# A change to a kernel

A Trainium2 kernel in Tile. Each change is traced through the code before it is run; then its result is given, and at the end why.

## The reference

~~~python
import jax, jax.numpy as jnp
from jax import lax
import numpy as np
D_MODEL = 1024
BATCH = 1
SEQ = 512
DEPTH = 2
MIX_WIDTH = D_MODEL
CONV_WIDTH = MIX_WIDTH // 2
ATT_WIDTH = MIX_WIDTH - CONV_WIDTH
HEAD_DIM = 64
N_ATT_HEADS = ATT_WIDTH // HEAD_DIM
N_CONV_GROUPS = CONV_WIDTH // HEAD_DIM
CONV_K = 3
N_MEM = 256
N_XHEADS = 4
XHEAD_DIM = D_MODEL // N_XHEADS
D_FF = 2816
Q_BLOCK = 128
EPS = 1e-6
IN_COLS = 3 * CONV_WIDTH + 3 * ATT_WIDTH + N_ATT_HEADS
SPLITS = [CONV_WIDTH, 2 * CONV_WIDTH, 3 * CONV_WIDTH,
          3 * CONV_WIDTH + ATT_WIDTH, 3 * CONV_WIDTH + 2 * ATT_WIDTH,
          3 * CONV_WIDTH + 3 * ATT_WIDTH]
kernel_name = "hybrid_conv_fox_macaron_memxattn"
def rmsnorm(x, g):
    xf = x.astype(jnp.float32)
    y = xf * lax.rsqrt(jnp.mean(xf * xf, axis=-1, keepdims=True) + EPS)
    return (y * g.astype(jnp.float32)).astype(x.dtype)
def swiglu(h, w_gu, w_down):
    gate, up = jnp.split(h @ w_gu, 2, axis=-1)
    return (jax.nn.silu(gate) * up) @ w_down
def causal_depthwise_conv(u, w):
    kern = w[:, None, :].astype(u.dtype)
    return lax.conv_general_dilated(
        u, kern, window_strides=(1,), padding=[(CONV_K - 1, 0)],
        dimension_numbers=('NWC', 'WIO', 'NWC'), feature_group_count=u.shape[-1])
def forgetting_attention(q, k, v, log_f):
    B, S, H, Dh = q.shape
    nb = S // Q_BLOCK
    scale = Dh ** -0.5
    c = jnp.cumsum(log_f, axis=1).transpose(0, 2, 1)
    qb = q.reshape(B, nb, Q_BLOCK, H, Dh).transpose(1, 0, 3, 2, 4)
    cqb = c.reshape(B, H, nb, Q_BLOCK).transpose(2, 0, 1, 3)
    kpos = jnp.arange(S)
    def block(args):
        i, q_i, cq_i = args
        s = jnp.einsum('bhqd,bkhd->bhqk', q_i, k,
                       preferred_element_type=jnp.float32) * scale
        s = s + cq_i[..., None] - c[:, :, None, :]
        qpos = i * Q_BLOCK + jnp.arange(Q_BLOCK)
        mask = kpos[None, :] <= qpos[:, None]
        s = jnp.where(mask, s, -jnp.inf)
        p = jax.nn.softmax(s, axis=-1)
        return jnp.einsum('bhqk,bkhd->bqhd', p.astype(v.dtype), v)
    out = lax.map(block, (jnp.arange(nb), qb, cqb))
    return out.transpose(1, 0, 2, 3, 4).reshape(B, S, H * Dh)
def memory_cross_attention(h, m, w_q, w_kv, w_o):
    B, S, _ = h.shape
    M = m.shape[1]
    q = (h @ w_q).reshape(B, S, N_XHEADS, XHEAD_DIM)
    k, v = jnp.split(m @ w_kv, 2, axis=-1)
    k = k.reshape(B, M, N_XHEADS, XHEAD_DIM)
    v = v.reshape(B, M, N_XHEADS, XHEAD_DIM)
    s = jnp.einsum('bshd,bmhd->bhsm', q, k,
                   preferred_element_type=jnp.float32) * (XHEAD_DIM ** -0.5)
    p = jax.nn.softmax(s, axis=-1)
    o = jnp.einsum('bhsm,bmhd->bshd', p.astype(v.dtype), v).reshape(B, S, D_MODEL)
    return o @ w_o
def setup_inputs(seed: int = 0) -> dict:
    key = jax.random.key(seed)
    ks = jax.random.split(key, 24)
    f32 = jnp.float32
    def w(k, shape, fan_in):
        return jax.random.normal(k, shape, f32) * (fan_in ** -0.5)
    def gain(k, shape):
        return 1.0 + 0.1 * jax.random.normal(k, shape, f32)
    return {
        "x": jax.random.normal(ks[0], (BATCH, SEQ, D_MODEL), f32),
        "mem": jax.random.normal(ks[1], (BATCH, N_MEM, D_MODEL), f32),
        "g_ffn1": gain(ks[2], (DEPTH, D_MODEL)),
        "w_ffn1_gu": w(ks[3], (DEPTH, D_MODEL, 2 * D_FF), D_MODEL),
        "w_ffn1_down": w(ks[4], (DEPTH, D_FF, D_MODEL), D_FF),
        "g_mix": gain(ks[5], (DEPTH, D_MODEL)),
        "w_mix_in": w(ks[6], (DEPTH, D_MODEL, IN_COLS), D_MODEL),
        "w_conv": w(ks[7], (DEPTH, CONV_K, CONV_WIDTH), CONV_K),
        "b_f": 2.0 + 0.5 * jax.random.normal(ks[8], (DEPTH, N_ATT_HEADS), f32),
        "g_conv_out": gain(ks[9], (DEPTH, CONV_WIDTH)),
        "g_att_out": gain(ks[10], (DEPTH, ATT_WIDTH)),
        "w_mix_out": w(ks[11], (DEPTH, MIX_WIDTH, D_MODEL), MIX_WIDTH),
        "g_xattn": gain(ks[12], (DEPTH, D_MODEL)),
        "g_mem": gain(ks[13], (DEPTH, D_MODEL)),
        "w_xq": w(ks[14], (DEPTH, D_MODEL, D_MODEL), D_MODEL),
        "w_xkv": w(ks[15], (DEPTH, D_MODEL, 2 * D_MODEL), D_MODEL),
        "w_xo": w(ks[16], (DEPTH, D_MODEL, D_MODEL), D_MODEL),
        "g_ffn2": gain(ks[17], (DEPTH, D_MODEL)),
        "w_ffn2_gu": w(ks[18], (DEPTH, D_MODEL, 2 * D_FF), D_MODEL),
        "w_ffn2_down": w(ks[19], (DEPTH, D_FF, D_MODEL), D_FF),
        "g_final": gain(ks[20], (D_MODEL,)),
    }
def reference(x, mem, g_ffn1, w_ffn1_gu, w_ffn1_down, g_mix, w_mix_in, w_conv, b_f,
              g_conv_out, g_att_out, w_mix_out, g_xattn, g_mem, w_xq, w_xkv, w_xo,
              g_ffn2, w_ffn2_gu, w_ffn2_down, g_final):
    B, S, _ = x.shape
    for l in range(DEPTH):
        x = x + 0.5 * swiglu(rmsnorm(x, g_ffn1[l]), w_ffn1_gu[l], w_ffn1_down[l])
        h = rmsnorm(x, g_mix[l])
        z = h @ w_mix_in[l]
        zb, zc, zv, zq, zk, zval, zf = jnp.split(z, SPLITS, axis=-1)
        y_conv = zb * causal_depthwise_conv(zc * zv, w_conv[l])
        log_f = jax.nn.log_sigmoid((zf + b_f[l]).astype(jnp.float32))
        q = zq.reshape(B, S, N_ATT_HEADS, HEAD_DIM)
        k = zk.reshape(B, S, N_ATT_HEADS, HEAD_DIM)
        v = zval.reshape(B, S, N_ATT_HEADS, HEAD_DIM)
        y_att = forgetting_attention(q, k, v, log_f)
        y = jnp.concatenate([rmsnorm(y_conv, g_conv_out[l]),
                             rmsnorm(y_att, g_att_out[l])], axis=-1)
        x = x + y @ w_mix_out[l]
        x = x + memory_cross_attention(rmsnorm(x, g_xattn[l]), rmsnorm(mem, g_mem[l]),
                                       w_xq[l], w_xkv[l], w_xo[l])
        x = x + 0.5 * swiglu(rmsnorm(x, g_ffn2[l]), w_ffn2_gu[l], w_ffn2_down[l])
    return rmsnorm(x, g_final)
_drawn_inputs = setup_inputs
def setup_inputs(seed=0):
    import zlib
    import numpy as np
    out = dict(_drawn_inputs(seed))
    spreads = {}
    factors = {'g_xattn': 5.229, 'g_mem': 3.328}
    for name, (base, spread) in spreads.items():
        noise = np.random.default_rng([zlib.crc32(name.encode()), seed]).standard_normal(out[name].shape)
        drawn = base * np.exp(spread * noise) if base else spread * noise
        out[name] = __import__('jax').numpy.asarray(drawn.astype(out[name].dtype))
    for name, factor in factors.items():
        out[name] = (out[name] * factor).astype(out[name].dtype)
    return out
~~~

## The kernel

This version passes the check below. Parts that the changes do not touch are left out, as marked.

~~~python
from contextlib import ExitStack
import concourse.bass as bass
import concourse.tile as tile
from concourse import mybir
from concourse._compat import with_exitstack
F32 = mybir.dt.float32
F32R = mybir.dt.float32r
AF = mybir.ActivationFunctionType
ALU = mybir.AluOpType
AX = mybir.AxisListType
PSUM = bass.MemoryType.PSUM
P = 128
D = 1024
S = 512
NM = 256
DEPTH = 2
DFF = 2816
KD = D // P
CW = 512
NT = S // P
NH = 8
NXH = 4
EPS = 1e-6
CHUNKS = (256, 512, 512, 512, 512, 512)
C_ID, C_ONE, C_MASK, C_COEF = 0, 128, 256, 768
N_COEF = 12
N_CONST = C_COEF + N_COEF
BIG_BUFS = 12
UNIT_BUFS = 3
AHEAD = 2
T_BUFS = 56
class Weights:
    def __init__(self, nc, big_pool, unit_pool):
        self.nc, self.big_pool, self.unit_pool = nc, big_pool, unit_pool
        self.raws, self.units, self.limits = [], [], []
        self.loaded = self.freed = self.split = self.taken = 0
        self.tiles, self.ready = {}, {}
        self.limit, self.slow = 0, 0
    def big(self, shape, dt=F32):
        return self.big_pool.tile(
            list(shape), dt, name="big", tag="big", padded_shape=[P, 1024 // shape[2] , shape[2]]
        )
    def raw(self, w, k0, nk, *cols):
        limit = self.limit
        if self.slow:
            self.slow -= 1
            limit = min(limit, self.limits[-1])
        self.limits.append(limit)
        self.raws.append((w, k0, nk, cols))
        return len(self.raws) - 1
    def unit(self, r, pre=None, after=None):
        self.units.append((r, pre, after or (lambda: self.free(r))))
    def block(self, w, k0, nk, *cols):
        self.unit(self.raw(w, k0, nk, *cols))
    def quads(self, w, c0, n):
        r, tmp = {}, {}
        def raw(q, h):
            r[q, h] = self.raw(w, 2 * h + (4 if q[0] == "2" else 0), 2, (c0 + (DFF if q[1] == "2" else 0), n))
        def tt(out, a, b, op):
            self.nc.vector.tensor_tensor(out=out, in0=a, in1=b, op=op)
            return out
        def block(q, h):
            return self.tiles[r[q, h]]
        def keep():
            pass
        def t3(h):
            tmp[h] = self.big((P, 2, n))
            return tt(tmp[h], block("22", h), block("12", h), ALU.subtract)
        def t2(h):
            return tt(tmp[h], tmp[h], block("11", h), ALU.add)
        def t1(h):
            return tt(block("11", h), block("12", h), block("11", h), ALU.subtract)
        def t4(h):
            return tt(block("21", h), block("21", h), tmp.pop(h), ALU.subtract)
        def freeing(*qs):
            return lambda: [self.free(r[q]) for q in qs]
        def product(i):
            for h in range(2):
                if i == 1:
                    raw("11", h)
                    self.unit(r["11", h], None, keep)
                elif i == 7:
                    raw("22", h)
                    raw("12", h)
                    self.unit(None, lambda h=h: t3(h), keep)
                elif i == 2:
                    raw("21", h)
                    self.unit(r["21", h], None, keep)
                elif i == 6:
                    self.unit(None, lambda h=h: t2(h), keep)
                elif i == 5:
                    self.unit(None, lambda h=h: t1(h), freeing(("11", h), ("12", h)))
                elif i == 4:
                    self.unit(None, lambda h=h: t4(h), freeing(("21", h)))
                else:
                    self.unit(r["22", h], None, freeing(("22", h)))
        return product
    def free(self, r):
        del self.tiles[r]
        self.freed += 1
        self.load()
    def load(self, most=None):
        while self.loaded < len(self.raws) and self.loaded - self.freed < self.limits[self.loaded]:
            if most is not None and self.loaded >= most:
                break
            w, k0, nk, cols = self.raws[self.loaded]
            t = self.big((P, nk, sum(n for _, n in cols)))
            at = 0
            for c0, n in cols:
                self.nc.sync.dma_start(
                    out=t[:, :, at : at + n],
                    in_=w[k0 * P : (k0 + nk) * P, c0 : c0 + n].rearrange("(k p) c -> p k c", p=P),
                )
                at += n
            self.tiles[self.loaded] = t
            self.loaded += 1
    def prefetch(self, n=AHEAD):
        while self.split < len(self.units) and self.split < self.taken + n:
            r, pre, after = self.units[self.split]
            src = pre() if pre else self.tiles[r]
            hi, lo = (
                self.unit_pool.tile(list(src.shape), F32R, name=e, tag=e, padded_shape=[P, 1024 // src.shape[2], src.shape[2]])
                for e in ("whi", "wlo")
            )
            self.nc.scalar.copy(out=hi, in_=src)
            self.nc.vector.tensor_tensor(out=lo, in0=src, in1=hi.bitcast(F32), op=ALU.subtract)
            self.ready[self.split] = (hi, lo)
            self.split += 1
            after()
    def take(self):
        self.prefetch(1)
        u = self.ready.pop(self.taken)
        self.taken += 1
        self.prefetch()
        return u
@with_exitstack
def trunk(ctx, tc, a, consts, out):
    nc = tc.nc
    cpool = ctx.enter_context(tc.tile_pool(name="cpool", bufs=1))
    big_pool = ctx.enter_context(tc.tile_pool(name="big", bufs=BIG_BUFS))
    unit_pool = ctx.enter_context(tc.tile_pool(name="unit", bufs=UNIT_BUFS))
    tpool = ctx.enter_context(tc.tile_pool(name="t", bufs=T_BUFS))
    spool = ctx.enter_context(tc.tile_pool(name="small", bufs=8))
    pspool = ctx.enter_context(tc.tile_pool(name="ps", bufs=8, space=PSUM))
    def T(dt=F32, shape=(P, 512)):
        return tpool.tile(list(shape), dt, name="t", tag="t")
    def SM(n):
        return spool.tile([P, n], F32, name="s", tag="s", padded_shape=[P, 8])
    def PS():
        return pspool.tile([P, 512], F32, name="ps", tag="ps")
    mm = nc.tensor.matmul
    def mm3(ps, lhs, rhs, first, last):
        pairs = ((lhs[0], rhs[0]), (lhs[0], rhs[1]), (lhs[1], rhs[0]))
        for i, (x, y) in enumerate(pairs):
            mm(ps, x, y, start=first and i == 0, stop=last and i == 2)
    def split(src, shape=(P, 512), n=None):
        hi, lo = T(F32R, shape), T(F32R, shape)
        h, l = (hi, lo) if n is None else (hi[:, :n], lo[:, :n])
        nc.scalar.copy(out=h, in_=src)
        nc.vector.tensor_tensor(out=l, in0=src, in1=h.bitcast(F32), op=ALU.subtract)
        return hi, lo
    def split_scaled(src, col, shape=(P, 512), hi=None, lo=None):
        if hi is None:
            hi, lo = T(F32R, shape), T(F32R, shape)
        nc.scalar.activation(out=hi, in_=src, func=AF.Copy, scale=col)
        nc.vector.scalar_tensor_tensor(
            out=lo, in0=src, scalar=col, in1=hi.bitcast(F32), op0=ALU.mult, op1=ALU.subtract
        )
        return hi, lo
    cst = cpool.tile([P, N_CONST], F32, name="cst")
    nc.sync.dma_start(out=cst[:, :C_MASK], in_=consts[:, :C_MASK])
    ident = cst[:, C_ID : C_ID + P]
    ones = cst[:, C_ONE : C_ONE + P]
    def coef(i, n=1):
        return cst[:, C_COEF + i : C_COEF + i + n]
    names = ("g_ffn1", "g_mix", "g_xattn", "g_mem", "g_ffn2")
    grow = cpool.tile([P, P], F32, name="grow")
    gcol = cpool.tile([P, P], F32, name="gcol")
    grow1 = cpool.tile([16, P], F32, name="grow1")
    nc.scalar.dma_start(out=grow1, in_=a["g_ffn1"].rearrange("l (j p) -> (l j) p", p=P))
    bf_row = cpool.tile([1, DEPTH * NH], F32, name="bf_row")
    def load_small():
        for i, n in enumerate(names):
            if i:
                nc.scalar.dma_start(
                    out=grow[16 * i : 16 * i + 16, :], in_=a[n].rearrange("l (j p) -> (l j) p", p=P)
                )
        nc.scalar.dma_start(out=grow[80:88, :], in_=a["g_final"].rearrange("(j p) -> j p", p=P))
        nc.scalar.dma_start(
            out=grow[88:96, :], in_=a["g_conv_out"].rearrange("l (j p) -> (l j) p", p=P)
        )
        nc.scalar.dma_start(
            out=grow[96:104, :], in_=a["g_att_out"].rearrange("l (j p) -> (l j) p", p=P)
        )
        nc.scalar.dma_start(
            out=grow[104:128, :], in_=a["w_conv"].rearrange("l k (j p) -> (l k j) p", p=P)
        )
        nc.scalar.dma_start(out=bf_row, in_=a["b_f"].rearrange("(o l) h -> o (l h)", o=1))
        nc.scalar.dma_start(out=cst[:, C_MASK:], in_=consts[:, C_MASK:])
    xin = {}
    def load_x(h):
        for u in range(2):
            both = big_pool.tile([P, 2, 512], F32, name="big", tag="big")
            nc.sync.dma_start(
                out=both,
                in_=a["x"][0, u * 256 : (u + 1) * 256, h * 512 : (h + 1) * 512].rearrange(
                    "(t p) c -> p t c", p=P
                ),
            )
            for t in range(2):
                xin[2 * u + t, h] = both[:, t, :]
    load_x(0)
    W = Weights(nc, big_pool, unit_pool)
    for l in range(DEPTH):
        for which in (1, 2):
            gu, dn = a[f"w_ffn{which}_gu"][l], a[f"w_ffn{which}_down"][l]
            if which == 2:
                w_in, w_out = a["w_mix_in"][l], a["w_mix_out"][l]
                W.limit = 4
                for k in range(4):
                    W.block(w_in, 2 * k, 2, (2560, 512))
# ... lines 222 to 227 left out
                for c in range(2):
                    for k in range(4):
                        W.block(a["w_xkv"][l], 2 * k, 2, (D + 512 * c, 512))
                W.limit = BIG_BUFS - 4
                for n in ("w_xq", "w_xo"):
                    for c in range(KD):
                        W.block(a[n][l], 0, KD, (P * c, P))
                W.slow = 10
            W.limit = BIG_BUFS - 2
            product = {}
            for op, c, i in ffn_plan():
                c0 = sum(CHUNKS[:c])
                if op == "plain":
                    W.block(gu, 2 * i, 2, (c0, 256), (DFF + c0, 256))
                elif op == "product":
                    if c not in product:
                        product[c] = W.quads(gu, c0, CHUNKS[c])
                    product[c](i)
                elif op == "down":
                    W.block(dn, c0 // P, CHUNKS[c] // P, (256 * i, 256))
    W.load(2)
    load_x(1)
    W.load()
    gps = PS()
    nc.tensor.transpose(gps[:, :16], grow1, ident[:16, :16])
    nc.vector.tensor_copy(out=gcol[:, :16], in_=gps[:, :16])
    def small():
        ps = PS()
        nc.tensor.transpose(ps[:, :P], grow, ident)
        nc.vector.tensor_copy(out=gcol[:, 16:], in_=ps[:, 16:P])
        for l in range(DEPTH):
            for q in range(8):
                nc.vector.tensor_copy(
                    out=bf_rep[:, l, q], in_=bf_v[:, l, :].unsqueeze(2).broadcast_to([1, NH, 2])
                )
        for l in range(DEPTH):
            mm(
                ps[:, P + l : P + l + 1], bf_rep[:, l].rearrange("o q h d -> o (q h d)"),
                ones[0:1, 0:1], start=True, stop=True,
            )
        nc.vector.tensor_copy(out=bf_col, in_=ps[:, P : P + DEPTH])
    def gain(n, l, j):
        return gcol[:, 16 * names.index(n) + 8 * l + j :][:, :1]
    def col(i):
        return gcol[:, i : i + 1]
    bf_rep = cpool.tile([1, DEPTH, 8, NH, 2], F32, name="bf_rep")
    bf_v = bf_row.rearrange("o (l h) -> o l h", l=DEPTH)
    bf_col = cpool.tile([P, DEPTH], F32, name="bf_col")
    mhalf = cpool.tile([P, NT], F32, name="mhalf")
    nc.vector.memset(mhalf, -0.5)
    class Norm:
        def __init__(self, width):
            self.width, self.acc = width, None
        def add(self, src):
            sq = T()
            nc.scalar.activation(out=sq, in_=src, func=AF.Square)
            if self.acc is None:
                self.acc = sq
            else:
                nc.vector.tensor_add(out=self.acc, in0=self.acc, in1=sq)
        def column(self):
            ps = PS()
            for t in range(NT):
                nc.tensor.transpose(
                    ps[:, t * P : (t + 1) * P], self.acc[:, t * P : (t + 1) * P], ident
                )
            v = SM(NT)
            nc.vector.tensor_reduce(
                out=v, in_=ps.rearrange("p (t f) -> p t f", t=NT), axis=AX.X, op=ALU.add
            )
            nc.vector.tensor_scalar(
                out=v, in0=v, scalar1=1.0 / self.width, scalar2=EPS, op0=ALU.mult, op1=ALU.add
            )
            self.r = SM(NT)
            nc.gpsimd.tensor_tensor(out=self.r, in0=v, in1=mhalf, op=ALU.pow)
            self.acc = None
        def spread(self):
            ps = PS()
            for t in range(NT):
                nc.tensor.transpose(
                    ps[:, t * P : (t + 1) * P], self.r[:, t : t + 1].broadcast_to([P, P]), ident
                )
            self.rb = T()
            nc.scalar.copy(out=self.rb, in_=ps)
    class Normed:
        def __init__(self, g):
            self.g, self.norm, self.h = g, Norm(D), [None] * KD
        def add(self, j):
            self.h[j] = split_scaled(x[j], self.g(j))
            self.norm.add(x[j])
    def normed(n, l):
        return Normed(lambda j: gain(n, l, j))
    def project(ps, w, h, c0=0, ks=None, nk=KD, first=None, last=None, n=512):
        ks = range(nk) if ks is None else ks
        for k in ks:
            mm3(
                ps[:, :n], [u[:, k, c0 : c0 + P] for u in w], [u[:, :n] for u in h[k]],
                first=(k == 0) if first is None else first and k == ks[0],
                last=(k == nk - 1) if last is None else last and k == ks[-1],
            )
    class FfnNormed:
        def __init__(self, g):
            self.g, self.norm = g, Norm(D)
            self.f, self.h, self.s, self.made = {}, {}, {}, {}
        def add(self, j):
            f = self.f[j] = T()
            nc.scalar.activation(out=f, in_=x[j], func=AF.Copy, scale=self.g(j))
            self.h[j] = split(f)
            self.norm.add(x[j])
        def part(self, i, k):
            if i in (1, 2, 4):
                half = slice(256, 512) if i == 4 else slice(0, 256)
                return [e[:, half] for e in self.h[k if i == 1 else k + 4]]
            return [e[:, k % 2, :] for e in self.made[i, k // 2]]
        def prepare(self, i):
            for k in range(4):
                a, b = self.f[k], self.f.get(k + 4)
                if i == 7:
                    s = self.s[k] = T()
                    o = s[:, :256]
                    nc.vector.tensor_sub(out=o, in0=a[:, :256], in1=a[:, 256:])
                elif i == 6:
                    s = self.s[k]
                    o = s[:, 256:]
                    nc.vector.tensor_add(out=s[:, :256], in0=a[:, 256:], in1=b[:, 256:])
                    nc.vector.tensor_sub(out=o, in0=s[:, :256], in1=a[:, :256])
                elif i == 5:
                    o = self.s[k][:, :256]
                else:
                    o = self.s.pop(k)[:, 256:]
                    nc.vector.tensor_sub(out=o, in0=b[:, :256], in1=o)
                    del self.f[k], self.f[k + 4]
                if k % 2 == 0:
                    self.made[i, k // 2] = T(F32R, (P, 2, 256)), T(F32R, (P, 2, 256))
                hi, lo = self.part(i, k)
                nc.scalar.copy(out=hi, in_=o)
                nc.vector.tensor_tensor(out=lo, in0=o, in1=hi.bitcast(F32), op=ALU.subtract)
    def ffn_normed(n, l):
        return FfnNormed(lambda j: gain(n, l, j))
    def swiglu_half(n, after, early=None):
        s, act, turned, banks = {}, {}, {}, []
        def product(c, i):
            m = CHUNKS[c]
            bank = [PS()[:, :m] for _ in range(2)]
            for h in range(2):
                w = W.take()
                for k in range(2):
                    for e in range(2):
                        mm3(
                            bank[e], [z[:, e * P : (e + 1) * P] for z in n.part(i, 2 * h + k)],
                            [z[:, k, :] for z in w], h == k == 0, h == k == 1,
                        )
            if c == 1 and i == 1:
                n.prepare(3)
            r = n.norm.r
            for e in range(2):
                ps = bank[e]
                if i in (1, 7):
                    s[i, e] = T()[:, :m]
                    nc.scalar.copy(out=s[i, e], in_=ps)
                elif i == 2:
                    act[c, e] = g = T()[:, :m]
                    nc.vector.tensor_add(out=g, in0=ps, in1=s[1, e])
                    nc.scalar.activation(out=g, in_=g, func=AF.Silu, scale=r[:, e : e + 1])
                elif i == 6:
                    v = s[1, e]
                    nc.vector.tensor_add(out=v, in0=ps, in1=v)
                    nc.vector.tensor_add(out=s[7, e], in0=v, in1=s[7, e])
                elif i == 5:
                    s[5, e] = T()[:, :m]
                    nc.vector.tensor_add(out=s[5, e], in0=ps, in1=s[7, e])
                    nc.vector.tensor_add(out=s[1, e], in0=ps, in1=s[1, e])
                elif i == 4:
                    act[c, 2 + e] = g = s.pop((7, e))
                    nc.vector.tensor_add(out=g, in0=ps, in1=g)
                    nc.scalar.activation(out=g, in_=g, func=AF.Silu, scale=r[:, 2 + e : 3 + e])
                    nc.vector.scalar_tensor_tensor(
                        out=g, in0=s.pop((5, e)), scalar=r[:, 2 + e : 3 + e], in1=g,
                        op0=ALU.mult, op1=ALU.mult,
                    )
                else:
                    v, g = s.pop((1, e)), act[c, e]
                    nc.vector.tensor_add(out=v, in0=ps, in1=v)
                    nc.vector.scalar_tensor_tensor(
                        out=g, in0=v, scalar=r[:, e : e + 1], in1=g, op0=ALU.mult, op1=ALU.mult
                    )
        def plain(i):
            if not i:
                banks.extend(PS() for _ in range(NT))
            w = W.take()
            if early and i == 1:
                early()
            for k in range(2):
                for t in range(NT):
                    mm3(
                        banks[t], [z[:, t * P : (t + 1) * P] for z in n.h[2 * i + k]],
                        [z[:, k, :] for z in w], i == k == 0, i == 3 and k == 1,
                    )
            if i == 2:
                n.norm.column()
            if i:
                n.prepare({1: 7, 2: 6, 3: 5}[i])
            if i == 3:
                r = n.norm.r
                for t in range(NT):
                    act[0, t] = g = T()[:, :256]
                    nc.scalar.activation(out=g, in_=banks[t][:, :256], func=AF.Silu, scale=r[:, t : t + 1])
                    nc.vector.scalar_tensor_tensor(
                        out=g, in0=banks[t][:, 256:], scalar=r[:, t : t + 1], in1=g,
                        op0=ALU.mult, op1=ALU.mult,
                    )
                banks.clear()
        def turn(c):
            g = [act.pop((c, t)) for t in range(NT)]
            turned[c] = []
            for f in range(CHUNKS[c] // P):
                ps = PS()
                for t in range(NT):
                    nc.tensor.transpose(ps[:, t * P : (t + 1) * P], g[t][:, f * P : (f + 1) * P], ident)
                turned[c].append(split(ps))
        def down(c, i):
            nk = CHUNKS[c] // P
            w = W.take()
            for e in range(2):
                j = 2 * i + e
                ps = PS()
                project(ps, w, turned[c], c0=e * P, nk=nk)
                nc.vector.scalar_tensor_tensor(
                    out=x[j], in0=ps, scalar=0.5, in1=x[j], op0=ALU.mult, op1=ALU.add
                )
                if c == len(CHUNKS) - 1:
                    after.add(j)
            if i == 3:
                del turned[c]
        for op, c, i in ffn_plan():
            if op == "plain":
                plain(i)
            elif op == "product":
                product(c, i)
            elif op == "turn":
                turn(c)
                if early and c == 2:
                    small()
            else:
                down(c, i)
        n.h.clear()
        n.made.clear()
    class Conv:
        def __init__(self, l, n):
            self.l, self.n, self.norm, self.y = l, n, Norm(CW), []
            self.rb2 = T()
            nc.scalar.activation(out=self.rb2, in_=n.norm.rb, func=AF.Square)
        def step(self, kind, i):
            ps = PS()
            project(ps, W.take(), self.n.h)
            t = T()
            if kind == "zc":
# ... lines 485 to 487 left out
            if kind == "zb":
                nc.vector.tensor_mul(out=t, in0=ps, in1=self.n.norm.rb)
                nc.vector.tensor_mul(out=t, in0=t, in1=self.u)
                self.norm.add(t)
                self.y.append(t)
                return
            nc.vector.tensor_mul(out=t, in0=ps, in1=self.c)
            self.u = o = T()
            tap = [col(104 + 12 * self.l + 4 * k + i) for k in range(3)]
            nc.scalar.activation(out=o, in_=t, func=AF.Copy, scale=tap[2])
            for s, w in ((1, tap[1]), (2, tap[0])):
                nc.vector.scalar_tensor_tensor(
                    out=o[:, s:], in0=t[:, : 512 - s], scalar=w, in1=o[:, s:], op0=ALU.mult, op1=ALU.add
                )
    def scaled(y, norm, base):
        for i, t in enumerate(y):
            nc.vector.scalar_tensor_tensor(
                out=t, in0=t, scalar=col(base + i), in1=norm.rb, op0=ALU.mult, op1=ALU.mult
            )
            yield split(t)
# ... lines 508 to 520 left out
        hi = T(F32R)
        nc.scalar.copy(out=hi, in_=c)
# ... lines 523 to 536 left out
    def by_size(a, b, c):
        return [a[:, :P], b[:, : 2 * P], a[:, P:], c]
    def pair():
        both = W.big((P, 2, 512), F32R)
        return both[:, 0, :], both[:, 1, :]
    def mixer(l, n, after):
        wf_raw = spool.tile([P, KD, NH], F32, name="wf_raw", tag="wf_raw", bufs=1)
# ... lines 544 to 557 left out
        wf2 = spool.tile([P, KD, NH, 2], F32, name="wf2", tag="wf2", bufs=1)
        nc.vector.tensor_copy(out=wf2, in_=wf_raw.unsqueeze(3).broadcast_to([P, KD, NH, 2]))
        wf = [unit_pool.tile([P, KD, P], F32R, name=f"w{e}", tag=f"w{e}") for e in ("hi", "lo")]
        rep = wf2.rearrange("p k h d -> p k (h d)").unsqueeze(2).broadcast_to([P, KD, 8, 16])
        w4 = [e.rearrange("p k (q c) -> p k q c", q=8) for e in wf]
        nc.scalar.copy(out=w4[0], in_=rep)
# ... lines 564 to 579 left out
        norm = Norm(CW)
# ... lines 581 to 610 left out
        def scores(h):
# ... lines 612 to 632 left out
            wsm[h] = w
        def turn(h):
            w = wsm.pop(h)
            his, los, pss = ([f() for _ in range(3)] for f in (lambda: T(F32R), lambda: T(F32R), PS))
            for kt, ps in enumerate(by_size(*pss)[::-1]):
                for t in range(kt, NT):
                    nc.tensor.transpose(
                        ps[:, (t - kt) * P : (t - kt + 1) * P],
                        w[t][:, kt * P : (kt + 1) * P], ident,
                    )
            for i, m in ((2, 512), (1, 256), (0, 512)):
                hi, lo, ps = his[i][:, :m], los[i][:, :m], pss[i][:, :m]
                nc.scalar.copy(out=hi, in_=ps)
                nc.vector.tensor_tensor(out=lo, in0=ps, in1=hi.bitcast(F32), op=ALU.subtract)
            wt[h] = list(zip(by_size(*his)[::-1], by_size(*los)[::-1]))
# ... lines 648 to 665 left out
        def job(n):
            for _ in range(n):
                kind, i = jobs.pop(0)
                (head_rows if kind in "qk" else conv.step)(kind, i)
# ... lines 670 to 703 left out
    def memory_load():
        for t in range(2):
            for h in range(2):
                mem_in[t, h] = T()
                nc.sync.dma_start(
                    out=mem_in[t, h], in_=a["mem"][0, t * P : (t + 1) * P, h * 512 : (h + 1) * 512]
                )
# ... lines 711 to 761 left out
    def memory_values(m):
# ... lines 763 to 776 left out
        return v
    def cross_attention(l, n, kT, v, after):
        q = [None] * KD
        o = [None] * KD
# ... lines 781 to 798 left out
        def scores(h):
# ... lines 800 to 829 left out
            return out
        def turn(w):
            out = []
            for mt in range(2):
                ps = PS()
                for t in range(NT):
                    nc.tensor.transpose(
                        ps[:, t * P : (t + 1) * P], w[t // 2][:, t % 2, mt * P : (mt + 1) * P], ident
                    )
                out.append(split(ps))
            return out
        def weigh(h, w):
            for d in range(2):
                c0 = (h % 2) * 256 + d * P
                ps = PS()
                for mt in range(2):
                    mm3(ps, [e[:, c0 : c0 + P] for e in v[mt][h // 2]], w[mt], mt == 0, mt == 1)
                o[2 * h + d] = split(ps)
        ws, wt = {}, {}
        for h in range(NXH):
            query(2 * h)
            if h >= 2:
                weigh(h - 2, wt.pop(h - 2))
            if h >= 1:
                ws[h - 1] = scores(h - 1)
            query(2 * h + 1)
            if h >= 1:
                wt[h - 1] = turn(ws.pop(h - 1))
        n.h = None
        ws[3] = scores(3)
        weigh(2, wt.pop(2))
        pss = [PS() for _ in range(2)]
        ww = [W.take() for _ in range(2)]
        project(pss[0], ww[0], o, ks=range(0, 6), first=True, last=False)
        wt[3] = turn(ws.pop(3))
        project(pss[1], ww[1], o, ks=range(0, 6), first=True, last=False)
        weigh(3, wt.pop(3))
        def done(j, ps):
            nc.vector.tensor_add(out=x[j], in0=ps, in1=x[j])
            after.add(j)
        ps2, w2 = PS(), W.take()
        project(ps2, w2, o, ks=range(0, 6), first=True, last=False)
        for i in range(2):
            project(pss[i], ww[i], o, ks=range(6, 8), first=False, last=True)
            done(i, pss[i])
        project(ps2, w2, o, ks=range(6, 8), first=False, last=True)
        done(2, ps2)
        for j in range(3, KD):
            ps = PS()
            project(ps, W.take(), o)
            done(j, ps)
    class Final:
        def __init__(self):
            self.norm = Norm(D)
            self.out = [T() for _ in range(2 * NT)]
            self.held = []
        def add(self, j):
            self.norm.add(x[j])
            xg = T()
            nc.scalar.activation(out=xg, in_=x[j], func=AF.Copy, scale=col(80 + j))
            self.turn()
            self.held.append((j, xg))
        def turn(self):
            if not self.held:
                return
            j, xg = self.held.pop()
            ps = PS()
            for t in range(NT):
                nc.tensor.transpose(ps[:, t * P : (t + 1) * P], xg[:, t * P : (t + 1) * P], ident)
            for t in range(NT):
                dst = self.out[2 * t + j // 4][:, (j % 4) * P : (j % 4 + 1) * P]
                if t % 2:
                    nc.vector.tensor_copy(out=dst, in_=ps[:, t * P : (t + 1) * P])
                else:
                    nc.scalar.copy(out=dst, in_=ps[:, t * P : (t + 1) * P])
        def finish(self):
            self.norm.column()
            self.turn()
            for t in range(NT):
                for h in range(2):
                    o = self.out[2 * t + h]
                    r = self.norm.r[:, t : t + 1]
                    if h:
                        nc.vector.tensor_scalar(out=o, in0=o, scalar1=r, scalar2=None, op0=ALU.mult)
                    else:
                        nc.scalar.activation(out=o, in_=o, func=AF.Copy, scale=r)
                    nc.sync.dma_start(
                        out=out[0, t * P : (t + 1) * P, h * 512 : (h + 1) * 512], in_=o
                    )
    x = [cpool.tile([P, 512], F32, name=f"x{j}") for j in range(KD)]
    n = ffn_normed("g_ffn1", 0)
    def bring(js):
        for j in js:
            ps = PS()
            for t in range(NT):
                nc.tensor.transpose(
                    ps[:, t * P : (t + 1) * P], xin[t, j // 4][:, (j % 4) * P : (j % 4 + 1) * P], ident
                )
            nc.vector.tensor_copy(out=x[j], in_=ps)
            n.add(j)
    def second():
        bring(range(4, KD))
        xin.clear()
        load_small()
    nc.vector.memset(grow, 0.0)
    bring(range(4))
    W.prefetch()
    early = second
    final = None
    for l in range(DEPTH):
        n2 = normed("g_mix", l)
        swiglu_half(n, n2, early)
        early = None
        n3 = normed("g_xattn", l)
        kv = mixer(l, n2, n3)
        n4 = ffn_normed("g_ffn2", l)
        cross_attention(l, n3, *kv, n4)
        if l == DEPTH - 1:
            n = final = Final()
        else:
            n = ffn_normed("g_ffn1", l + 1)
        swiglu_half(n4, n)
    final.finish()
MIX_COL = {"q": 1536, "k": 2048, "zc": 512, "zv": 1024, "zb": 0}
_CONV = [(n, i) for i in range(4) for n in ("zc", "zv", "zb")]
_HEADS = [[("q", p), ("k", p)] for p in range(4)]
MIX = (
    _HEADS[0] + _CONV[:4] + _HEADS[1] + _CONV[4:6] + _HEADS[2] + _CONV[6:8] + _HEADS[3] + _CONV[8:]
)
MIX_FIRST = 5
MIX_STEP = [1, 3, 1, 3, 1, 3, 1, 1, 1, 0]
def ffn_plan():
    out, last = [("plain", 0, i) for i in range(4)], len(CHUNKS) - 1
    for c in range(1, len(CHUNKS)):
        d = [("down", c - 1, i) for i in range(4)]
        p = {i: ("product", c, i) for i in range(1, 8)}
        t = ("turn", c - 1, 0)
        out += [p[1], t, p[7], d[0], p[2], d[1], p[6], d[2], p[5], p[4], p[3], d[3]]
    out += [("turn", last, 0)] + [("down", last, i) for i in range(4)]
    return out
_INS = [
    "x", "mem", "g_ffn1", "w_ffn1_gu", "w_ffn1_down", "g_mix", "w_mix_in", "w_conv", "b_f",
    "g_conv_out", "g_att_out", "w_mix_out", "g_xattn", "g_mem", "w_xq", "w_xkv", "w_xo",
    "g_ffn2", "w_ffn2_gu", "w_ffn2_down", "g_final",
]
def _constants():
# ... lines 976 to 979 left out
    c[:, C_ONE : C_ONE + P] = 1.0
    c[:, C_MASK + 384 : C_MASK + 512] = np.where(i[None, :] > i[:, None], -3.0e38, 0.0)
    odd, block, head = i % 2, (i // 16) % 4, (i % 16) // 2
    k = C_COEF
# ... lines 984 to 992 left out
def kernel(**inputs):
# ... lines 994 to 998 left out
    for name in _INS:
        v = np.ascontiguousarray(inputs[name])
        arrays[f"in_{name}"] = v
        aps[name] = nc.dram_tensor(
# ... lines 1003 to 1005 left out
    consts = nc.dram_tensor("in_consts", (P, N_CONST), F32, kind="ExternalInput").ap()
    out = nc.dram_tensor("out_0", (1, S, D), F32, kind="ExternalOutput").ap()
# ... lines 1008 to 1012 left out
~~~

## The check

Each version is built for the chip and then run in the instruction-level simulator with its race detector on. The run must end, and the outputs must be finite and agree with the reference within bounds. A version can fail by a data race, a semaphore race, a deadlock, NaN or inf, wrong values, a read of memory that it has not written, or a refusal by the build. The simulator fills memory that was never written with NaN and refuses most reads of bytes that still belong to an earlier tile. Tile gives a tile its slot at its first write; tiles of one tag take their slots in the order in which the code first writes them, while other ready work may be reordered; a deadlock over slots is found when the kernel is built.

## Change 1, to the kernel above

~~~diff
--- before.py
+++ after.py
@@ -48,8 +48,8 @@
         self.limits.append(limit)
         self.raws.append((w, k0, nk, cols))
         return len(self.raws) - 1
-    def unit(self, r, pre=None, after=None):
-        self.units.append((r, pre, after or (lambda: self.free(r))))
+    def unit(self, r, pre=None, after=None, keep=False):
+        self.units.append((r, pre, after or (lambda: self.free(r)), keep))
     def block(self, w, k0, nk, *cols):
         self.unit(self.raw(w, k0, nk, *cols))
     def quads(self, w, c0, n):
@@ -116,12 +116,16 @@
             self.loaded += 1
     def prefetch(self, n=AHEAD):
         while self.split < len(self.units) and self.split < self.taken + n:
-            r, pre, after = self.units[self.split]
+            r, pre, after, keep = self.units[self.split]
             src = pre() if pre else self.tiles[r]
-            hi, lo = (
-                self.unit_pool.tile(list(src.shape), F32R, name=e, tag=e, padded_shape=[P, 1024 // src.shape[2], src.shape[2]])
-                for e in ("whi", "wlo")
-            )
+            if keep:
+                hi, lo = (self.big(src.shape, F32R) for _ in range(2))
+            else:
+                k, m = src.shape[1:]
+                hi, lo = (
+                    self.unit_pool.tile([P, k, m], F32R, name=e, tag=e, padded_shape=[P, 1024 // m, m])
+                    for e in ("whi", "wlo")
+                )
             self.nc.scalar.copy(out=hi, in_=src)
             self.nc.vector.tensor_tensor(out=lo, in0=src, in1=hi.bitcast(F32), op=ALU.subtract)
             self.ready[self.split] = (hi, lo)
@@ -173,6 +177,9 @@
     ones = cst[:, C_ONE : C_ONE + P]
     def coef(i, n=1):
         return cst[:, C_COEF + i : C_COEF + i + n]
+    warm = cpool.tile([1, 1], F32, name="warm")
+    nc.vector.memset(warm, 0.0)
+    nc.scalar.activation(out=warm, in_=warm, func=AF.Silu)
     names = ("g_ffn1", "g_mix", "g_xattn", "g_mem", "g_ffn2")
     grow = cpool.tile([P, P], F32, name="grow")
     gcol = cpool.tile([P, P], F32, name="gcol")
@@ -182,21 +189,20 @@
     def load_small():
         for i, n in enumerate(names):
             if i:
-                nc.scalar.dma_start(
+                nc.sync.dma_start(
                     out=grow[16 * i : 16 * i + 16, :], in_=a[n].rearrange("l (j p) -> (l j) p", p=P)
                 )
-        nc.scalar.dma_start(out=grow[80:88, :], in_=a["g_final"].rearrange("(j p) -> j p", p=P))
-        nc.scalar.dma_start(
+        nc.sync.dma_start(
             out=grow[88:96, :], in_=a["g_conv_out"].rearrange("l (j p) -> (l j) p", p=P)
         )
-        nc.scalar.dma_start(
+        nc.sync.dma_start(
             out=grow[96:104, :], in_=a["g_att_out"].rearrange("l (j p) -> (l j) p", p=P)
         )
-        nc.scalar.dma_start(
+        nc.sync.dma_start(
             out=grow[104:128, :], in_=a["w_conv"].rearrange("l k (j p) -> (l k j) p", p=P)
         )
-        nc.scalar.dma_start(out=bf_row, in_=a["b_f"].rearrange("(o l) h -> o (l h)", o=1))
-        nc.scalar.dma_start(out=cst[:, C_MASK:], in_=consts[:, C_MASK:])
+        nc.sync.dma_start(out=bf_row, in_=a["b_f"].rearrange("(o l) h -> o (l h)", o=1))
+        nc.sync.dma_start(out=cst[:, C_MASK:], in_=consts[:, C_MASK:])
     xin = {}
     def load_x(h):
         for u in range(2):
@@ -243,11 +249,15 @@
                     if c not in product:
                         product[c] = W.quads(gu, c0, CHUNKS[c])
                     product[c](i)
+                elif op == "down" and l == DEPTH - 1 and which == 2 and c == len(CHUNKS) - 1:
+                    W.limit = 4
+                    W.unit(W.raw(dn, c0 // P + 2 * (i % 2), 2, (512 * (i // 2), 512)), keep=True)
                 elif op == "down":
                     W.block(dn, c0 // P, CHUNKS[c] // P, (256 * i, 256))
     W.load(2)
     load_x(1)
     W.load()
+    load_small()
     gps = PS()
     nc.tensor.transpose(gps[:, :16], grow1, ident[:16, :16])
     nc.vector.tensor_copy(out=gcol[:, :16], in_=gps[:, :16])
@@ -364,7 +374,7 @@
                 nc.vector.tensor_tensor(out=lo, in0=o, in1=hi.bitcast(F32), op=ALU.subtract)
     def ffn_normed(n, l):
         return FfnNormed(lambda j: gain(n, l, j))
-    def swiglu_half(n, after, early=None):
+    def swiglu_half(n, after=None, early=None):
         s, act, turned, banks = {}, {}, {}, []
         def product(c, i):
             m = CHUNKS[c]
@@ -459,7 +469,55 @@
                     after.add(j)
             if i == 3:
                 del turned[c]
+        def leave(c):
+            xs, gfin = {}, [T(), T()]
+            for h in range(2):
+                g = a["g_final"][h * 512 : (h + 1) * 512].rearrange("(o d) -> o d", o=1)
+                nc.sync.dma_start(out=gfin[h], in_=g.broadcast_to([P, 512]))
+            for h in range(2):
+                for t in range(NT):
+                    ps = PS()
+                    for j in range(4):
+                        nc.tensor.transpose(
+                            ps[:, j * P : (j + 1) * P], x[4 * h + j][:, t * P : (t + 1) * P], ident
+                        )
+                    xs[t, h] = T()
+                    nc.scalar.copy(out=xs[t, h], in_=ps)
+            turn(c)
+            w = [W.take() for _ in range(4)]
+            for t in range(NT):
+                ss, v, r = SM(2), SM(1), SM(1)
+                for h in range(2):
+                    ps, o = PS(), xs[t, h]
+                    for k in range(4):
+                        mm3(
+                            ps, [e[:, t * P : (t + 1) * P] for e in turned[c][k]],
+                            [e[:, k % 2, :] for e in w[2 * h + k // 2]], k == 0, k == 3,
+                        )
+                    nc.vector.scalar_tensor_tensor(
+                        out=o, in0=ps, scalar=0.5, in1=o, op0=ALU.mult, op1=ALU.add
+                    )
+                    sq = T()
+                    nc.scalar.activation(out=sq, in_=o, func=AF.Square, accum_out=ss[:, h : h + 1])
+                nc.vector.tensor_add(out=v, in0=ss[:, 0:1], in1=ss[:, 1:2])
+                nc.vector.tensor_scalar(
+                    out=v, in0=v, scalar1=1.0 / D, scalar2=EPS, op0=ALU.mult, op1=ALU.add
+                )
+                nc.gpsimd.tensor_tensor(out=r, in0=v, in1=mhalf[:, 0:1], op=ALU.pow)
+                for h in range(2):
+                    o = xs.pop((t, h))
+                    nc.vector.scalar_tensor_tensor(
+                        out=o, in0=o, scalar=r, in1=gfin[h],
+                        op0=ALU.mult, op1=ALU.mult,
+                    )
+                    nc.sync.dma_start(
+                        out=out[0, t * P : (t + 1) * P, h * 512 : (h + 1) * 512], in_=o
+                    )
         for op, c, i in ffn_plan():
+            if after is None and c == len(CHUNKS) - 1 and op != "product":
+                if op == "turn":
+                    leave(c)
+                continue
             if op == "plain":
                 plain(i)
             elif op == "product":
@@ -878,44 +936,6 @@
             ps = PS()
             project(ps, W.take(), o)
             done(j, ps)
-    class Final:
-        def __init__(self):
-            self.norm = Norm(D)
-            self.out = [T() for _ in range(2 * NT)]
-            self.held = []
-        def add(self, j):
-            self.norm.add(x[j])
-            xg = T()
-            nc.scalar.activation(out=xg, in_=x[j], func=AF.Copy, scale=col(80 + j))
-            self.turn()
-            self.held.append((j, xg))
-        def turn(self):
-            if not self.held:
-                return
-            j, xg = self.held.pop()
-            ps = PS()
-            for t in range(NT):
-                nc.tensor.transpose(ps[:, t * P : (t + 1) * P], xg[:, t * P : (t + 1) * P], ident)
-            for t in range(NT):
-                dst = self.out[2 * t + j // 4][:, (j % 4) * P : (j % 4 + 1) * P]
-                if t % 2:
-                    nc.vector.tensor_copy(out=dst, in_=ps[:, t * P : (t + 1) * P])
-                else:
-                    nc.scalar.copy(out=dst, in_=ps[:, t * P : (t + 1) * P])
-        def finish(self):
-            self.norm.column()
-            self.turn()
-            for t in range(NT):
-                for h in range(2):
-                    o = self.out[2 * t + h]
-                    r = self.norm.r[:, t : t + 1]
-                    if h:
-                        nc.vector.tensor_scalar(out=o, in0=o, scalar1=r, scalar2=None, op0=ALU.mult)
-                    else:
-                        nc.scalar.activation(out=o, in_=o, func=AF.Copy, scale=r)
-                    nc.sync.dma_start(
-                        out=out[0, t * P : (t + 1) * P, h * 512 : (h + 1) * 512], in_=o
-                    )
     x = [cpool.tile([P, 512], F32, name=f"x{j}") for j in range(KD)]
     n = ffn_normed("g_ffn1", 0)
     def bring(js):
@@ -930,12 +950,10 @@
     def second():
         bring(range(4, KD))
         xin.clear()
-        load_small()
     nc.vector.memset(grow, 0.0)
     bring(range(4))
     W.prefetch()
     early = second
-    final = None
     for l in range(DEPTH):
         n2 = normed("g_mix", l)
         swiglu_half(n, n2, early)
@@ -945,11 +963,10 @@
         n4 = ffn_normed("g_ffn2", l)
         cross_attention(l, n3, *kv, n4)
         if l == DEPTH - 1:
-            n = final = Final()
+            swiglu_half(n4)
         else:
             n = ffn_normed("g_ffn1", l + 1)
-        swiglu_half(n4, n)
-    final.finish()
+            swiglu_half(n4, n)
 MIX_COL = {"q": 1536, "k": 2048, "zc": 512, "zv": 1024, "zb": 0}
 _CONV = [(n, i) for i in range(4) for n in ("zc", "zv", "zb")]
 _HEADS = [[("q", p), ("k", p)] for p in range(4)]
~~~

### Trace

1. Hunks in order.
- `unit` gains a `keep` flag in `self.units`.
- `prefetch`: kept units put `hi, lo` in tag `big` (12 slots) instead of `whi`/`wlo`.
- New `warm` [1,1] in `cpool`: VectorE memset, ScalarE Silu.
- `load_small`: DMAs move from the scalar to the sync queue; the load of `grow[80:88]` goes.
- Weight plan: the last `down` chunk becomes four kept [P,2,512] units with `W.limit = 4`.
- `load_small()` is called after `W.load()`.
- `swiglu_half` takes `after=None`.
- New `leave(c)`: tags `t`, `s`, `ps`, reads `x`, `mhalf`, `g_final`, writes `out`; the plan loop skips the last `down` ops.
- `Final` is removed.
- `second()` loses `load_small()`.
- The layer loop calls `swiglu_half(n4)` last.

2. Who writes `grow` last before it is read? In the passing code the order is `nc.vector.memset(grow, 0.0)`, then `second()` with `load_small()`, then `small()`. After the change `load_small()` runs directly after `W.load()`, while the memset stays as a context line just above `bring(range(4))`, further down the body. Program order is now: DMAs into `grow[16:80]`, `[88:96]`, `[96:104]`, `[104:128]`; memset over all 128 partitions; `nc.tensor.transpose(ps[:, :P], grow, ident)` in `small()`. Tile tracks the write-after-write, so the memset waits for the DMAs' completion and then erases them. The accesses are ordered and every byte is written, rows 0:16 and 80:88 included. The transpose reads zeros on every schedule.

3. What do the zeros reach? `tensor_copy(out=gcol[:, 16:], in_=ps[:, 16:P])` makes columns 16 to 127 zero. `gain` reads column `16*index + 8*l + j`: `g_mix` 16..31, `g_xattn` 32..47, `g_mem` 48..63, `g_ffn2` 64..79, all zero. The conv taps `col(104 + 12*l + 4*k + i)` and the output gains at 88..103 are zero too. `g_ffn1` (columns 0..15) comes from `grow1` and survives. `bf_row` and `cst[:, C_MASK:]` are not touched by the memset. The mixer, the cross attention and the second FFN then add nothing to `x` in both layers, where the reference adds terms of the size of `x` itself.

4. Do the zeros turn into NaN or inf? `split_scaled(x[j], self.g(j))` gives hi = lo = 0. `Norm` on `x` squares the unscaled `x[j]` and is unaffected. `Norm(CW)` on a zero input gives `v = 0/512 + EPS`, and `pow(1e-6, -0.5)` is 1000; zero times 1000 is zero. Silu of 0 is 0. Query-key products are zero, which leaves only the forget bias and mask in the scores. The softmax lines in both `scores` are left out; the printed lines contain no division by a quantity that becomes zero. The printed path stays finite.

5. Can the earlier call stall the start? Tag `big` is asked for 2 tiles by `load_x(0)`, 2 by `W.load(2)`, 2 by `load_x(1)` and 8 more up to the limit of 10: 14 requests for 12 slots. Raws 8 and 9 need two of those slots to be released, and the two `load_x(0)` tiles can give them. Their only readers are the transposes in `bring(range(4))`, which take 4 PSUM banks beside `gps`, 5 of 8, and need no VectorE instruction. The memset waiting on VectorE therefore holds no slot back. The transposes read `cst[:, 0:128]`, written by the first DMA; the moved DMA writes columns 256 onward, and it needs no pool slot, so it is ready work that may go ahead of the blocked loads. No cycle is formed by the printed lines.

6. Indices of the kept units. `c0 = 256 + 4*512 = 2304`, `c0 // P = 18`. i=0: row blocks 18,19, columns 0:512; i=1: 20,21, columns 0:512; i=2: 18,19, columns 512:1024; i=3: 20,21, columns 512:1024. The last row is 22*128 = 2816 = `DFF`. `leave` reads `w[2*h + k//2]` at `k % 2`: h=0,k=0 is block 18; h=0,k=3 is unit 1, block 21; h=1,k=2 is unit 3, block 20, columns 512:1024. `turned[5][k]` holds feature block 18+k on partitions, tokens along the free axis, so `e[:, t*P:(t+1)*P]` is a 128×128 stationary operand and the output is tokens × 512 fp32, one bank. `start` falls on k=0, `stop` on k=3. The product matches.

7. Slots of `big` at the end. Before product 5 of chunk 5 is split, eight quad raws are live with two `tmp` tiles, and the raw of down (4,3) has limit 10. Product 5 frees 11 and 12: live raws are 21×2, 22×2 and that down raw, 5. Product 4 frees two, giving 3 < 4, and kept raw 0 loads. Product 3 frees two and loads kept raws 1 and 2; splitting down (4,3) loads kept raw 3. Each is in `self.tiles` before its split. Splits then hold 4+2, 3+4, 2+6, 1+8 tiles: at most 9 of 12. The shape and dtype equal those of `pair()`, [P,2,512] float32r, 4 KiB per partition, so the tag does not grow.

8. Control flow. With `after is None`, only `("turn", 5, 0)` and the four `("down", 5, i)` are diverted; `leave` takes four units, matching the four planned. `down(4, 3)` precedes the turn in `ffn_plan`, so `x` holds chunks 0 to 4 when it is transposed. `after.add(j)` needs `c == 5` in `down` and is never reached with `None`.

9. Operands in `leave`. Tag `t`: 2 `gfin`, 8 `xs`, 4 `act`, 8 `turned`, up to 8 `sq`, 30 of 56; the 8 `Final.out` tiles are gone. Tag `s`: 3 per trip, released within the trip, against 8 slots. The `gfin` DMA repeats its fp32 source over 128 partitions without a cast; the Trainium skill, "DMA: Bandwidth & Descriptors", allows a source to repeat and forbids it only for a destination. The residual op has one PSUM input and one SBUF input. `ss[:, 0:1]` and `ss[:, 1:2]` are written by `accum_out` at h=0 and h=1 before `tensor_add` reads them. The GpSimd `pow` has SBUF operands only, and `mhalf` is set by its memset. All inputs start at partition 0. The eight stores cover 4×128 rows by 2×512 columns, each element once.

10. `warm` is written by its memset before the Silu reads it, and nothing else uses it. The removed `Final` carried no explicit semaphores; its waits were generated per tile and leave with it. Column 80+j has no printed reader left.

11. Weighing. Steps 5 to 10 find the new tail, its slots and its operands sound, with the start-up order of step 5 as the only residual risk at build time. Step 2 is certain on every schedule: the memset follows the moved loads and zeroes every gain but `g_ffn1` and `g_final`, and all conv taps. It is ordered and fully written, so neither the race detector nor the unwritten-memory check should fire, and step 4 keeps the values finite. The forecast is a run that ends with finite outputs far from the reference.

Verdict before the run: it gives wrong values (chance of passing: 2 in 100).

### Result

The version gave wrong values.

~~~text
output 0 (1, 512, 1024): relative error 1.253e+00 (under 2e-2 is asked for); farthest at (0, 74, 25): 3.8470380306243896 for -2.8321640491485596
~~~

## Trying a fix

Step 2 found it. The relative error of 1.253e+00 against 2e-2, with 3.847 for -2.832 at (0, 74, 25), fits gains and conv taps zeroed by the late memset of `grow`. The repair sets the memset before `load_small()`, since rows 80:88 still need it.

~~~diff
--- before.py
+++ after.py
@@ -258,4 +258,5 @@
     load_x(1)
     W.load()
+    nc.vector.memset(grow, 0.0)
     load_small()
     gps = PS()
@@ -951,5 +952,4 @@
         bring(range(4, KD))
         xin.clear()
-    nc.vector.memset(grow, 0.0)
     bring(range(4))
     W.prefetch()
~~~

The loads now overwrite the zeros, and the transpose in `small()` reads real gains and taps, with zeros only in rows 0:16 and 80:88, whose columns nothing uses. The memset waits for nothing, so the loads behind it gain no cycle, and no slot is added. A fault in `leave` that the wrong values hid is the remaining risk, though trace steps 6 to 9 find its indices and operands sound. A pass is likely. Chance of passing: 94 in 100.

The patched version passed the check.

The run confirms that the order of the memset and the loads was the fault and that no second fault that the check finds hid behind it; the patched version was not run on a chip. The patch cures the fault: the loads are again the last writers. It gives up no part of the change. Setting the memset right after the allocation of `grow` would mend it as well.

## Why change 1 failed

Tile keeps two writes to the same bytes in the order in which the code makes them, so a read sees the last writer before it in program order. In the passing kernel that was `load_small()`, because `second()` called it after the memset. Moving the call alone removed this protection. A chip would be harmed too, since the code itself orders the erasure after the loads.

The trace in hindsight. The forecast of wrong values was right. Step 2 decided it, by placing the memset between the moved `load_small()` and the transpose. Step 3's claim that three blocks add nothing and step 4's finiteness rested partly on left-out lines; the finite output bears out step 4. Step 5 did not need the moved DMA to go ahead of the blocked loads, since the transposes that can free their slots read no byte that this DMA writes; the run ended, so no deadlock formed at start-up. The patched version keeps `leave`, the kept units and `warm` unchanged and passes, which bears out the conclusions of steps 6 to 10 in the simulator, though not each slot count.

To carry over. When a load is moved earlier, list every writer of its destination tile in the new program order and check that no other write to the loaded bytes now falls between the load and a read that needs it. An ordered overwrite raises no race; here it showed only as wrong values.
